# A change to a kernel

A Trainium2 kernel in raw Bass for eight cores. Each change is traced through the code before it is run; then its result is given, and at the end why.

## The inputs

From the reference program:

~~~python
D_MODEL = 1024
BATCH = 32
SEQ = 256
DEPTH = 2
DEC_BATCH = 4
DEC_SEQ = 1024
PAST_LEN = 256
GRID_W = 64
N_EVEN = (DEPTH + 1) // 2
N_ODD = DEPTH // 2
W_A = D_MODEL
SSM_GROUP = 16
G_A = W_A // SSM_GROUP
P_A = 64
DT_MIN = 1e-3
DT_MAX = 1e-1
DH = 64
H_B = D_MODEL // (2 * DH)
W_B = H_B * 2 * DH
QB = 128
ROPE_BASE = 10000.0
ROT_HALF = DH // 2
ROT_FREQS = DH // 4
E_IN = 2 * W_A + 4 * W_B
W_C = 2 * D_MODEL
NG_C = 8
GC_C = W_C // NG_C
ALPHA = (2 * DEPTH) ** 0.25
BETA = (8 * DEPTH) ** -0.25
LN_EPS = 1e-5
F32 = jnp.float32
def setup_inputs(seed: int = 0) -> dict:
    key = jax.random.key(seed)
    ks = jax.random.split(key, 40)
    def nrm(k, shape, s):
        return jax.random.normal(k, shape, F32) * s
    n_idx = jnp.arange(P_A, dtype=F32)
    return {
        'x_prompt': nrm(ks[0], (BATCH, SEQ, D_MODEL), 1.0),
        'x_sample': nrm(ks[1], (DEC_BATCH, DEC_SEQ, D_MODEL), 1.0),
        'cache_k': nrm(ks[2], (DEC_BATCH, N_EVEN, PAST_LEN, H_B, 2, DH), 1.0),
        'cache_v': nrm(ks[3], (DEC_BATCH, N_EVEN, PAST_LEN, H_B, 2 * DH), 1.0),
        'state_ssm_re': nrm(ks[4], (DEC_BATCH, N_EVEN, 2, G_A, P_A), 0.5),
        'state_ssm_im': nrm(ks[5], (DEC_BATCH, N_EVEN, 2, G_A, P_A), 0.5),
        'c': nrm(ks[6], (DEC_BATCH, D_MODEL), 1.0),
        'c_ctx': nrm(ks[7], (D_MODEL,), 1.0),
        'w_mod': nrm(ks[8], (DEPTH, D_MODEL, 3 * D_MODEL), D_MODEL ** -0.5),
        'b_mod': nrm(ks[9], (DEPTH, 3 * D_MODEL), 0.02),
        'ln_g': 1.0 + nrm(ks[10], (DEPTH, D_MODEL), 0.02),
        'ln_b': nrm(ks[11], (DEPTH, D_MODEL), 0.02),
        'w_in_e': nrm(ks[12], (N_EVEN, D_MODEL, E_IN), D_MODEL ** -0.5),
        'ssm_lam_re': -0.5 + nrm(ks[13], (N_EVEN, 2, G_A, P_A), 0.01),
        'ssm_lam_im': math.pi * n_idx + nrm(ks[14], (N_EVEN, 2, G_A, P_A), 0.01),
        'ssm_log_dt': jax.random.uniform(ks[15], (N_EVEN, 2, G_A), F32, math.log(DT_MIN), math.log(DT_MAX)),
        'ssm_b_re': nrm(ks[16], (N_EVEN, 2, G_A, P_A, SSM_GROUP), (2 * SSM_GROUP) ** -0.5),
        'ssm_b_im': nrm(ks[17], (N_EVEN, 2, G_A, P_A, SSM_GROUP), (2 * SSM_GROUP) ** -0.5),
        'ssm_c_re': nrm(ks[18], (N_EVEN, 2, G_A, SSM_GROUP, P_A), P_A ** -0.5),
        'ssm_c_im': nrm(ks[19], (N_EVEN, 2, G_A, SSM_GROUP, P_A), P_A ** -0.5),
        'ssm_d': nrm(ks[20], (N_EVEN, W_A), 1.0),
        'w_glu': nrm(ks[21], (N_EVEN, W_A, W_A), W_A ** -0.5),
        'b_glu': nrm(ks[22], (N_EVEN, W_A), 0.02),
        'lam_q1': nrm(ks[23], (N_EVEN, DH), 0.1),
        'lam_k1': nrm(ks[24], (N_EVEN, DH), 0.1),
        'lam_q2': nrm(ks[25], (N_EVEN, DH), 0.1),
        'lam_k2': nrm(ks[26], (N_EVEN, DH), 0.1),
        'subln_g': 1.0 + nrm(ks[27], (N_EVEN, 2 * DH), 0.02),
        'w_out_e': nrm(ks[28], (N_EVEN, W_A + W_B, D_MODEL), (W_A + W_B) ** -0.5 * BETA),
        'w_in_o': nrm(ks[29], (N_ODD, D_MODEL, 2 * W_C), D_MODEL ** -0.5),
        'w_fno': nrm(ks[30], (N_ODD, W_C, W_C), W_C ** -0.5),
        'b_fno': nrm(ks[31], (N_ODD, W_C), 0.02),
        'w_out_o': nrm(ks[32], (N_ODD, W_C, D_MODEL), W_C ** -0.5 * BETA),
    }
~~~

## The kernel

This version passes the check below. Parts that the changes do not touch are left out, as marked.

~~~python
import contextlib
import math
import numpy as np
import concourse.bass as bass
import concourse.mybir as mybir
from concourse.bass_utils import run_bass_kernel_spmd
F32 = mybir.dt.float32
BF16 = mybir.dt.bfloat16
ALU = mybir.AluOpType
AF = mybir.ActivationFunctionType
AX = mybir.AxisListType
NCORES = 8
# ... lines 13 to 28 left out
        self.seen = {}
    def up(self, *label):
        self.n += 1
        if label:
            self.sems.table[label] = (self.name, self.n)
        return self.sems.sem(self.name), 1
# ... lines 35 to 38 left out
    def wait_own(self):
        self.wait_val(self.name, self.n)
# ... lines 41 to 48 left out
    def up(self, slot, *label):
        self.sent[slot] = self.sent.get(slot, 0) + 16
        if label:
            self.sems.table[label] = ("d_" + slot, self.sent[slot])
        return self.sems.sem("d_" + slot), 16
    def wait_all(self, q):
        for slot, val in self.sent.items():
            q.wait_val("d_" + slot, val)
class Kern:
    def __init__(self, nc, dr, es, table):
        self.nc, self.dr, self.table = nc, dr, table
        def sb(name, shape, dt):
            return es.enter_context(nc.sbuf_tensor("m_" + name, shape, dt))
        self.H = sb("H", [128, 12288], BF16)
        self.U = sb("U", [128, 12288], BF16)
        self.X = sb("X", [128, 26624], BF16)
        self.Y = sb("Y", [128, 28672], BF16)
        self.wr = [sb(f"wr{i}", [128, 4096], BF16) for i in range(5)]
        self.stats = sb("stats", [128, 3, 2, 6], F32)
        self.mv = sb("mv", [128, 3, 2], F32)
        self.rstd = sb("rstd", [128, 3], F32)
        self.nmr = sb("nmr", [128, 3], F32)
        self.stats2 = sb("stats2", [128, 3, 2, 6], F32)
        self.mv2 = sb("mv2", [128, 3, 2], F32)
        self.rstd2 = sb("rstd2", [128, 3], F32)
        self.nmr2 = sb("nmr2", [128, 3], F32)
        self.identf = sb("identf", [128, 128], F32)
        self.identb = sb("identb", [128, 128], BF16)
        self.pswf = self.H[:, 0:256].bitcast(F32)
        self.pswb = sb("pswb", [128, 128], BF16)
        self.A8 = sb("A8", [128, 2, 64], F32)
        self.h0 = sb("h0", [128, 2, 64], F32)
        self.keep = sb("keep", [128, 1], F32)
        self.nlam = sb("nlam", [128, 1], F32)
        self.subg = sb("subg", [128, 1], F32)
        self.bglu = sb("bglu", [128, 8], F32)
        self.nz = sb("nz", [128, 2], F32)
        self.bfno = sb("bfno", [128, 16], F32)
        self.cc = sb("cc", [128, 8, 2], F32)
        self.sc = sb("sc", [128, 8, 2], BF16)
        self.mcol = sb("mcol", [128, 2, 2, 8, 2], F32)
        self.zz = sb("zz", [128, 2, 32, 3], F32)
        self.q12 = sb("q12", [128, 2, 2, 32, 3], F32)
        self.a8 = sb("a8", [128, 2, 2, 32, 3], F32)
        self.fo = [sb(f"fo{i}", [96, 128], F32) for i in range(2)]
        self.nmx = sb("nmx", [128, 4], F32)
        self.Z = sb("Z", [128, 2, 2, 12], F32)
        self.rz1 = sb("rz1", [128, 2], F32)
        self.cmb = sb("cmb", [128, 2], F32)
        self.dg = [sb(f"dg{i}", [128, 128], BF16) for i in range(2)]
        self.ssq = sb("ssq", [128, 2, 12], F32)
        self.w2 = sb("w2", [128, 12], F32)
        self.var = sb("var", [128, 12], F32)
        self.rs = sb("rs", [128, 12], F32)
        self.mhalf = sb("mhalf", [128, 12], F32)
        self.junk = sb("junk", [128, 128], BF16)
        self.maskF = sb("maskF", [128, 128], F32)
        self.maskB = sb("maskB", [128, 128], F32)
        self.Dcol = sb("Dcol", [128, 64], F32)
        self.lq = sb("lq", [128, 4, 64], F32)
        self.lsum = sb("lsum", [128, 2], F32)
        self.PS = es.enter_context(nc.psum_tensor("m_ps", [128, 4096], F32))
        H, U, X, Y = self.H, self.U, self.X, self.Y
        small = [0]
        def K1(n):
            small[0] += n
            return X[:, 24576 + small[0] - n:24576 + small[0]].bitcast(F32)
        self.hT = H[:].rearrange("p (k t) -> p k t", t=1536)
        self.ug = U[:].rearrange("p (g c) -> p g c", c=192)
        self.yb = U[:].rearrange("p (k t) -> p k t", t=1536)
        self.ucs = [U[:, i * 3072:(i + 1) * 3072].rearrange("p (t n) -> p t n", n=256) for i in range(2)]
        self.ucs2 = [U[:, i * 3072:(i + 1) * 3072].rearrange("p (t n) -> p t n", n=512) for i in range(2)]
        self.nyq = U[:, 6144:6240].rearrange("p (t g) -> p t g", g=8)
        self.fA = [U[:, 6400 + i * 1024:7424 + i * 1024].bitcast(F32) for i in range(2)]
        self.nyr = U[0:8, 8448:9984]
        self.xn = X[:, 0:12288].rearrange("p (t n) -> p t n", n=1024)
        self.sm = {n: K1(128) for n in ["dt", "ldr", "ldi", "c", "s", "mag", "e2", "t1", "t2", "t3", "t4", "den", "fr"]}
        self.sm.update({"am1": self.sm["dt"], "fi": self.sm["mag"], "half": self.sm["t4"]})
        self.xin = [X[:, 12288 + i * 2048:14336 + i * 2048].bitcast(F32) for i in range(4)]
        self.uaA = X[:, 0:4096].rearrange("p (g s m) -> p g s m", s=8, m=16)
        self.uaB = X[0:64, 4096:8192].rearrange("p (g s m) -> p g s m", s=8, m=16)
        self.Xp = X[:, 0:25344].bitcast(F32).rearrange("p (r g l k) -> p r g l k", r=2, g=32, l=6)
# ... lines 131 to 136 stand in the diff
        self.Pm = [[X[:, 16896 + (2 * i + m) * 1280:16896 + (2 * i + m + 1) * 1280] for m in range(2)] for i in range(2)]
        self.Osb = X[:, 22016:26624].bitcast(F32).rearrange("p (t e) -> p t e", e=128)
        self.xt = [X[:, 12288 + i * 2048:14336 + i * 2048].bitcast(F32) for i in range(2)]
        self.z = [X[:, 16384 + i * 2048:18432 + i * 2048].bitcast(F32) for i in range(3)]
        self.gate = X[:, 22528:26624].bitcast(F32).rearrange("p (c n) -> p c n", n=1024)
        self.mixedT = X[:, 0:24576].rearrange("p (k t) -> p k t", t=1536)
        self.zo = [X[:, 24576 + i * 1024:25600 + i * 1024].bitcast(F32) for i in range(2)]
        self.ropeC, self.ropeS = Y[:, 0:1024], Y[:, 1024:2048]
        self.ra = [Y[:, 2048 + i * 1024:2560 + i * 1024] for i in range(2)]
        self.rb = [Y[:, 2560 + i * 1024:3072 + i * 1024] for i in range(2)]
        self.gaT = Y[:, 0:12288].rearrange("p (k t) -> p k t", t=1536)
        self.tk1 = [X[:, 8192 + i * 1024:9216 + i * 1024].bitcast(F32) for i in range(6)]
        self.tk2 = [Y[:, 6144 + i * 1024:7168 + i * 1024].bitcast(F32) for i in range(6)]
        self.LR, self.LI, self.LDT = (K1(128) for _ in range(3))
        self.PP, self.PN = (X[:, 20480 + s * 2048:22528 + s * 2048].bitcast(F32).rearrange("p (k r g) -> p k r g", k=8, r=2) for s in range(2))
        self.T = [X[:, 14336 + i * 2048:16384 + i * 2048].bitcast(F32) for i in range(2)]
        self.T4 = self.T + [X[:, 18432 + i * 2048:20480 + i * 2048].bitcast(F32) for i in range(2)]
        self.PQ = [[X[:, 18432 + (4 * s + i) * 1024:19456 + (4 * s + i) * 1024].rearrange("p (g n) -> p g n", n=128) for i in range(4)] for s in range(2)]
        self.E = [[Y[:, 4096 + (2 * s + r) * 1024:5120 + (2 * s + r) * 1024].bitcast(F32).rearrange("p (g k) -> p g k", k=8) for r in range(2)] for s in range(2)]
        self.B = [Y[:, 8192 + r * 2048:10240 + r * 2048].bitcast(F32).rearrange("p (g m) -> p g m", m=16) for r in range(2)]
        self.Cc = [Y[:, 19456 + r * 2048:21504 + r * 2048].bitcast(F32).rearrange("p (g m) -> p g m", m=16) for r in range(2)]
        self.Mop = Y[:, 23552:24576].rearrange("p (g n) -> p g n", n=128)
        self.Wop = Y[:, 17408:19456].rearrange("p (g r n) -> p g r n", g=8, r=2)
        self.Wb = [Y[:, 12288 + i * 1024:13312 + i * 1024].rearrange("p (g r n) -> p g r n", g=4, r=2) for i in range(2)]
        self.Mv = [Y[:, 14336 + i * 1536:14848 + i * 1536].rearrange("p (g n) -> p g n", n=128) for i in range(2)]
        self.Qv = [Y[:, 14848 + i * 1536:15872 + i * 1536].rearrange("p (g r n) -> p g r n", g=4, r=2) for i in range(2)]
        self.Sb = [Y[:, 17408 + i * 1536:18944 + i * 1536].rearrange("p (r g c) -> p r g c", r=2, g=4) for i in range(2)]
        self.Sb6 = [Y[:, 17408 + i * 1536:18944 + i * 1536].rearrange("p (r g a c) -> p r g a c", r=2, g=4, a=6) for i in range(2)]
        self.gaA = [Y[:, 20480 + i * 2048:21504 + i * 2048].rearrange("p (j n) -> p j n", n=128) for i in range(2)]
        self.gaB = [Y[0:64, 21504 + i * 2048:22528 + i * 2048].rearrange("p (j n) -> p j n", n=128) for i in range(2)]
        self.fm = [Y[:, 24576 + i * 1536:26112 + i * 1536] for i in range(2)]
        self.mrow0 = [Y[0:2, c:c + 1024].bitcast(F32) for c in (12288, 13312, 14336, 15360, 16384, 27648)]
        self.mrow1 = [Y[0:2, 17408 + i * 1024:18432 + i * 1024].bitcast(F32) for i in range(2)]
        self.AT = [Y[:, 21504 + i * 1280:22784 + i * 1280].rearrange("p (t n) -> p t n", n=128) for i in range(2)]
        self.gz = [Y[:, 24064 + i * 1536:25600 + i * 1536] for i in range(2)]
        self.ob = Y[:, 27136:28672].rearrange("p (t e) -> p t e", e=128)
        self.CL = Y[:, 0:8192].rearrange("p (t n) -> p t n", n=1024)
        self.SL = Y[:, 8192:16384].rearrange("p (t n) -> p t n", n=1024)
        self.C2 = Y[:, 16384:16896].rearrange("p (t n) -> p t n", n=256)
        self.S2 = Y[:, 16896:17408].rearrange("p (t n) -> p t n", n=256)
        self.uT = [Y[:, 21504 + i * 3072:24576 + i * 3072].rearrange("p (k t) -> p k t", t=1536) for i in range(2)]
        self.cs256 = Y[:, 27648:28160].rearrange("p (k n) -> p k n", n=256)
        self.yo = Y[:, 0:24576].rearrange("p (k t) -> p k t", t=1536)
        self.lng = [Y[:, 17408:19456].bitcast(F32), Y[:, 24576:26624].bitcast(F32)]
        self.lnb = [Y[:, 19456:21504].bitcast(F32), Y[:, 26624:28672].bitcast(F32)]
    def bank(self, b, n=1):
        return self.PS[:, 512 * b:512 * (b + n)]
    def bankb(self, b):
        return self.PS[:, 512 * b:512 * (b + 1)].bitcast(BF16)
    def mrow(self, l, n):
        return self.mrow1[n % 2] if l else self.mrow0[n]
    def bk(self, *lab):
        return self.table.get(("bank",) + lab, 0)
    def wview(self, lab, kt, n):
        i = self.table.get(("slot",) + lab, 0)
        return self.wr[i][:, 0:kt * n].rearrange("p (k n) -> p k n", n=n)
NU = 96
QK = [(kind, h, tb) for kind in "qk" for h in range(8) for tb in range(3)]
def rope_no(kind, h, tb):
    return 16 * "qk".index(kind) + 2 * h + tb
def rounds(kind):
    return [(0, 6, 0, 2)] if kind else [(0, 6, 0, 4), (1, 7, 4, 4), (2, 6, 8, 2)]
def unit(i):
    h, t = divmod(i, 12)
    return h, t, int(t >= 8)
def seg_of(b, n):
    s = (12 * n) % 18
    return [(0, 12, 6), (6, 0, 6)] if s == 12 else [(0, s, 12)]
def pe_program(q, e, K):
    frees = {b: [] for b in range(8)}
    def take(*banks):
        for b in banks:
            for lab in frees[b]:
                q.wait_ge(*lab)
    turn = [0]
    def bank3(*lab):
        b = turn[0] % 3
        turn[0] += 1
        K.table[("bank",) + lab] = b
        take(b)
# ... lines 217 to 256 left out
        e.matmul(K.bank(3), lhsT=K.identb[:], rhs=K.ra[r % 2], start=True, stop=False)
        e.matmul(K.bank(3), lhsT=K.pswb[:], rhs=K.rb[r % 2], start=False, stop=True).then_inc(*q.up("rot", r))
# ... lines 259 to 278 left out
        P, I, R, N = K.PQ[gq % 2]
# ... lines 280 to 339 left out
    def s5_x(h, blk):
        q.wait_ge("Wb", h, blk)
        for pair in range(2):
            for ri in range(2):
# ... lines 344 to 349 left out
                mm.then_inc(*q.up("X", h, blk, pair, ri))
# ... lines 351 to 364 left out
        frees[4] = [("gaA", h, blk)]
        take(5)
        for gl in range(4):
            gr = 32 * h + 4 * blk + gl
            po = K.bank(5)[0:64, gl * 128:(gl + 1) * 128]
            e.matmul(po, lhsT=K.ug[:, gr, 0:64], rhs=Mv[:, gl, :], start=True, stop=False)
            e.matmul(po, lhsT=Sb[:, 0, gl, 0:64], rhs=Qv[:, gl, 0, :], start=False, stop=False)
            mm = e.matmul(po, lhsT=Sb[:, 1, gl, 0:64], rhs=Qv[:, gl, 1, :], start=False, stop=True)
        mm.then_inc(*q.up("YB", h, blk))
        frees[5] = [("gaB", h, blk)]
    def ga_t(h, k4):
        kt = 4 * h + k4
        q.wait_ge("gaA", h, 2 * k4 + 1)
        q.wait_ge("gaB", h, 2 * k4 + 1)
        take(6)
        for j in range(8):
            mm = e.transpose(K.bankb(6)[:, j * 128:(j + 1) * 128], K.gaA[kt % 2][:, j, :], K.identb[:])
        mm.then_inc(*q.up("gaTtA", kt))
        frees[6] = [("gaTA", kt)]
        take(7)
        for j in range(8):
            mm = e.transpose(K.bankb(7)[:, j * 64:(j + 1) * 64], K.gaB[kt % 2][:, j, :], K.identb[0:64, 0:64])
        mm.then_inc(*q.up("gaTtB", kt))
        frees[7] = [("gaTB", kt)]
    def tok(kind, n2, tt):
        wv = K.wview(("w" + kind, n2), 8, 512)
        q.wait_ge("w" + kind, n2)
        b = bank3("tok", kind, n2, tt)
        for kt in range(8):
            mm = e.matmul(K.bank(b), lhsT=K.hT[:, kt, tt * 128:(tt + 1) * 128], rhs=wv[:, kt, :], start=(kt == 0), stop=(kt == 7))
        mm.then_inc(*q.up("tokm", kind, n2, tt))
        frees[b] = [("tok", kind, n2, tt)]
    def zproj(kind):
        for f in range(8):
            wv = K.wview(("w" + kind, f // 4), 8, 512)
            q.wait_ge("w" + kind, f // 4)
            for tb in range(3):
                b = (3 * f + tb) % 4
                take(b)
                for kt in range(8):
                    mm = e.matmul(K.bank(b), lhsT=wv[:, kt, (f % 4) * 128:(f % 4 + 1) * 128], rhs=K.hT[:, kt, tb * 512:(tb + 1) * 512],
                                  start=(kt == 0), stop=(kt == 7))
                mm.then_inc(*q.up("zm", kind, f, tb))
                frees[b] = [("zv", kind, f, tb)]
    def fin_t(h):
        q.wait_ge("scan", h)
        for ri in range(2):
            for tr in range(2):
                i = 2 * ri + tr
                b = 6 + i % 2
                take(b)
                e.transpose(K.bank(b)[0:96, 0:128], K.Xq[:, ri, 96 * tr:96 * tr + 96, 32], K.identf[:]).then_inc(*q.up("finT", h, i))
                frees[b] = [("fo", h, i)]
    def glu():
        for kt in range(8):
            q.wait_ge("gaTA", kt)
            q.wait_ge("gaTB", kt)
        for ot in range(8):
            wg = K.wview(("wglu", ot // 4), 8, 512)
            q.wait_ge("wglu", ot // 4)
            for tb in range(3):
                i = 3 * ot + tb
                b = i % 4
                take(b)
                for kt in range(8):
                    mm = e.matmul(K.bank(b), lhsT=wg[:, kt, (ot % 4) * 128:(ot % 4 + 1) * 128], rhs=K.gaT[:, kt, tb * 512:(tb + 1) * 512],
                                  start=(kt == 0), stop=(kt == 7))
                mm.then_inc(*q.up("glu", i))
                frees[b] = [("gsig", i)]
    def attn():
        def scores(i, m):
            h, t, kind = unit(i)
            Qt, Kt = K.Qt[h % 2][m], K.Kt[h % 2][m]
            take(3 * m, 3 * m + 1, 3 * m + 2)
            if t == 0:
                q.wait_ge("Q", h, m)
                q.wait_ge("K", h, m)
                q.wait_ge("Kc", h, m)
                if h < 2:
                    q.wait_ge("mask", h, m)
# ... lines 445 to 454 stand in the diff
        def a_t(i):
            h, t, kind = unit(i)
            q.wait_ge("dg", i)
            for r, b, k0, n in rounds(kind):
                take(b)
                for k in range(n):
                    ks = slice((k0 + k) * 128, (k0 + k + 1) * 128)
                    po = K.bank(b)[:, k * 128:(k + 1) * 128]
                    e.matmul(po, lhsT=K.Pm[i % 2][0][:, ks], rhs=K.identb[:], start=True, stop=False)
                    mm = e.matmul(po, lhsT=K.Pm[i % 2][1][:, ks], rhs=K.dg[i % 2][:], start=False, stop=True)
                mm.then_inc(*q.up("AT", i, r))
                frees[b] = [("ATv", i, r)]
        def pv(i):
            h, t, kind = unit(i)
            if t == 0:
                q.wait_ge("V", h)
                q.wait_ge("Vc", h)
            take(6)
            po = K.bank(6)[:, 384:512]
            tiles = [10 + 2 * ((t - 8) // 2), 11 + 2 * ((t - 8) // 2)] if kind else range(10)
            for k, vt in enumerate(tiles):
                if k % 4 == 0:
                    q.wait_ge("ATv", i, k // 4)
                mm = e.matmul(po, lhsT=K.AT[i % 2][:, k, :], rhs=K.V[h % 2][:, vt, :], start=(k == 0), stop=(k == len(tiles) - 1))
            mm.then_inc(*q.up("pv", i))
            frees[6] = [("O", i)]
        def yb_t(h, r):
            q.wait_ge("ob", h)
            take(7)
            for k in range(4):
                mm = e.transpose(K.bankb(7)[:, k * 128:(k + 1) * 128], K.ob[:, 4 * r + k, :], K.identb[:])
            mm.then_inc(*q.up("ybT", h, r))
            frees[7] = [("yb", h, r)]
        scores(0, 0)
        scores(0, 1)
        for i in range(NU + 8):
            if i + 1 < NU:
                scores(i + 1, 0)
            if 1 <= i <= NU:
                a_t(i - 1)
            if i + 1 < NU:
                scores(i + 1, 1)
            if 1 <= i <= NU:
                pv(i - 1)
            h, o = divmod(i, 12)
            if h >= 1 and 4 <= o <= 6:
                yb_t(h - 1, o - 4)
            if 1 <= h <= 6 and o == 8:
                mod_row(1, h - 1, 7)
            if 1 <= h <= 4 and o == 10:
                mod_col(1, h - 1, 7)
    def outp(l):
        if l == 0:
            for i in range(24):
                q.wait_ge("ya", i)
            for h in range(8):
                for r in range(3):
                    q.wait_ge("yb", h, r)
        else:
            for i in range(48):
                q.wait_ge("fy", i)
        for tt in range(12):
            p = 2 * (tt % 3)
            take(p, p + 1)
            for half in range(2):
                for kt in range(16):
                    wv = K.wview(("wo", l, kt // 4), 4, 1024)
                    q.wait_ge("wo", l, kt // 4)
                    y = K.yo[:, kt, :] if l else K.hT[:, kt, :] if kt < 8 else K.yb[:, kt - 8, :]
                    mm = e.matmul(K.bank(p + half), lhsT=y[:, tt * 128:(tt + 1) * 128], rhs=wv[:, kt % 4, half * 512:(half + 1) * 512],
                                  start=(kt == 0), stop=(kt == 15))
            mm.then_inc(*q.up("om", l, tt))
            frees[p] = frees[p + 1] = [("zg", l, tt)]
    def fourier():
        def up(fg):
            wv = K.wview(("wuo", fg // 2), 8, 512)
            q.wait_ge("wuo", fg // 2)
            for k2 in range(2):
                c0 = (fg % 2) * 256 + k2 * 128
                for tb in range(3):
                    b = (3 * k2 + tb) % 2
                    take(b)
                    for kt in range(8):
                        mm = e.matmul(K.bank(b), lhsT=wv[:, kt, c0:c0 + 128], rhs=K.hT[:, kt, tb * 512:(tb + 1) * 512], start=(kt == 0), stop=(kt == 7))
                    mm.then_inc(*q.up("fu", fg, k2, tb))
                    frees[b] = [("uT", fg, k2, tb)]
# ... lines 541 to 653 left out
def act_program(q, e, K):
# ... lines 655 to 733 left out
    def prep_tables():
        S = K.sm
# ... lines 736 to 741 left out
        e.activation(out=S["c"], in_=S["half"], func=AF.Sin).then_inc(*q.up("c0"))
# ... lines 743 to 751 left out
    def xf(h, blk):
        for pair in range(2):
            for ri in range(2):
                q.wait_ge("X", h, blk, pair, ri)
# ... lines 756 to 781 left out
    def gelu(h, blk):
        kt = 4 * h + blk // 2
        c0 = (blk % 2) * 64
# ... lines 785 to 787 left out
        for nm, b, pn, ga in (("A", 4, 128, K.gaA), ("B", 5, 64, K.gaB)):
            q.wait_ge("Y" + nm, h, blk)
            e.activation(out=ga[kt % 2][:, :, c0:c0 + 64].rearrange("q j (g n) -> q g j n", n=16),
# ... lines 791 to 872 left out
        def up(fg):
            if fg == 0:
                q.wait_ge("om", 0, 11)
            elif fg >= 2:
                q.wait_ge("fcs", fg - 2, 5)
            for k2 in range(2):
                for tb in range(3):
                    q.wait_ge("fu", fg, k2, tb)
                    copy(K.uT[fg % 2][:, k2, tb * 512:(tb + 1) * 512], K.bank((3 * k2 + tb) % 2), "uT", fg, k2, tb)
# ... lines 882 to 961 left out
def dve_program(q, e, K):
# ... lines 963 to 1010 left out
    def prep_small():
        S = K.sm
# ... lines 1013 to 1024 left out
        e.reduce_sum(out=K.lsum[:], in_=lprod, axis=AX.X).then_inc(*q.up("lsum"))
        q.wait_ge("lexp")
        e.scalar_tensor_tensor(out=K.nlam[:], in0=K.lsum[:, 1:2], scalar=-0.2, in1=K.lsum[:, 0:1], op0=ALU.add, op1=ALU.subtract).then_inc(*q.up("nlamv"))
        q.wait_ge("c0")
# ... lines 1029 to 1069 left out
        S = K.sm
# ... lines 1071 to 1161 left out
    def xb(h, blk):
        for pair in range(2):
            for ri in range(2):
                q.wait_ge("X", h, blk, pair, ri)
# ... lines 1166 to 1231 left out
    def attn():
        def mx(i, m):
# ... lines 1234 to 1238 left out
            e.reduce_max(out=K.nmx[:, c:c + 1], in_=K.bank(3 * m, 3)[:, 0:256 if kind else 1280], axis=AX.X, negate=True).then_inc(*q.up("nm", i, m))
# ... lines 1240 to 1379 left out
    ln_out(0)
    first_stage()
    for i in range(18, 24):
        q.wait_ge("tkw", i)
    q.wait_ge("ugTA", 7)
    q.wait_ge("ugTB", 7)
    q.wait_ge("sQ", 7)
    for blk in range(8):
        xb(0, blk)
    scan(0)
    for blk in range(9):
        if blk < 8:
            sb_b(0, blk)
        if blk >= 1:
            if blk == 1:
                q.wait_ge("finT", 0, 3)
            q.wait_own()
            xb(1, blk - 1)
            if blk % 2 == 0:
                ga_t(0, blk // 2 - 1)
    scan(1)
    for blk in range(9):
        if blk < 8:
            sb_b(1, blk)
        if blk >= 2 and blk % 2 == 0:
            ga_t(1, blk // 2 - 1)
    glu()
    attn()
    outp(0)
    ln_out(1)
    fourier()
    fno()
    outp(1)
def pool_program(q, e, K, dma):
    dr = K.dr
    held = [None] * 5
    count = [0]
    def load(lab, src, kt, n, done):
        i = count[0] % 5
        count[0] += 1
        K.table[("slot",) + lab] = i
        if held[i]:
            q.wait_ge(*held[i])
        e.dma_start(out=K.wr[i][:, 0:kt * n], in_=src).then_inc(*dma.up(f"wr{i}", *lab))
        held[i] = done
    def caches(h):
        for m in range(2):
            if h >= 2:
                q.wait_ge("S", 12 * (h - 2) + 11, m)
            e.dma_start(out=K.Kt[h % 2][m][0:64, 0:256], in_=dr["cache_k"][h, m]).then_inc(*dma.up(f"Kc{h % 2}{m}", "Kc", h, m))
        if h >= 2:
            q.wait_ge("pv", 12 * (h - 2) + 11)
        e.dma_start(out=K.V[h % 2][:, 0:2, :], in_=dr["cache_v"][h]).then_inc(*dma.up(f"Vc{h % 2}", "Vc", h))
    e.memset(K.mhalf[:], -0.5).then_inc(*q.up("mhalf"))
    for n in range(4):
        load(("wmod", 0, n), dr["wmod"][0, n], 8, 512, ("mod", 0, n))
    load(("wq", 0), dr["win_e"][4], 8, 512, ("qk", "q", 3, 2))
    e.dma_start(out=K.ropeC, in_=dr["ropeC"]).then_inc(*dma.up("ropeC", "ropeC"))
    e.dma_start(out=K.ropeS, in_=dr["ropeS"]).then_inc(*dma.up("ropeS", "ropeS"))
    load(("wu", 0), dr["win_e"][0], 8, 512, ("um", 0, 7, 1))
    load(("wq", 1), dr["win_e"][5], 8, 512, ("qk", "q", 7, 2))
    load(("wu", 1), dr["win_e"][1], 8, 512, ("um", 1, 7, 1))
    for n in (4, 5):
        load(("wmod", 0, n), dr["wmod"][0, n], 8, 512, ("mod", 0, n))
    for n in range(2):
        load(("wk", n), dr["win_e"][6 + n], 8, 512, ("tokm", "k", n, 11))
    for n in range(2):
        load(("wv", n), dr["win_e"][8 + n], 8, 512, ("tokm", "v", n, 11))
    for n in range(2):
        load(("wzb", n), dr["win_e"][10 + n], 8, 512, ("zm", "zb", 4 * n + 3, 2))
    load(("wza", 0), dr["win_e"][2], 8, 512, ("zm", "za", 3, 2))
    for n in range(2):
        for tt in range(12):
            i = 24 + 12 * n + tt
            q.wait_ge("tok", "v", n, tt)
            e.dma_start(out=dr["vs"][4 * n:4 * n + 4, :, tt, :].rearrange("h p e -> p h e"),
                        in_=K.tk2[i % 6].rearrange("p (h e) -> p h e", e=128)).then_inc(*dma.up(f"vs{i % 6}", "vsw", i))
    load(("wza", 1), dr["win_e"][3], 8, 512, ("zm", "za", 7, 2))
    for n in range(2):
        load(("wglu", n), dr["wglu"][n], 8, 512, ("glu", 12 * n + 11))
# ... lines 1460 to 1465 stand in the diff
            e.dma_start(out=K.Kt[i][m][64:68, 0:1280], in_=dr["kmask"]).then_inc(*dma.up(f"mask{i}{m}", "mask", i, m))
    caches(0)
    caches(1)
    for n in range(3):
        load(("wmod", 1, n), dr["wmod"][1, n], 8, 512, ("mod", 1, n))
    q.wait_ge("glu", 23)
    q.wait_ge("ya", 23)
    for n in range(3, 5):
        load(("wmod", 1, n), dr["wmod"][1, n], 8, 512, ("mod", 1, n))
    e.dma_start(out=K.C2, in_=dr["c2"].rearrange("p (t n) -> p t n", n=256)).then_inc(*dma.up("C2", "C2"))
    e.dma_start(out=K.S2, in_=dr["s2"].rearrange("p (t n) -> p t n", n=256)).then_inc(*dma.up("S2", "S2"))
    e.dma_start(out=K.CL, in_=dr["cl"].rearrange("p (t n) -> p t n", n=1024)).then_inc(*dma.up("CL", "CL"))
    e.dma_start(out=K.SL, in_=dr["sl"].rearrange("p (t n) -> p t n", n=1024)).then_inc(*dma.up("SL", "SL"))
    for h in range(8):
        q.wait_ge("var", h)
        q.wait_ge("mhalf")
        if h:
            q.wait_ge("ob", h - 1)
        e.tensor_tensor(out=K.rs[:], in0=K.var[:], in1=K.mhalf[:], op=ALU.pow).then_inc(*q.up("rs", h))
        if h < 6:
            caches(h + 2)
        if h == 1:
            load(("wmod", 1, 5), dr["wmod"][1, 5], 8, 512, ("mod", 1, 5))
        elif 2 <= h <= 5:
            load(("wo", 0, h - 2), dr["wout_e"][h - 2], 4, 1024, ("om", 0, 11))
        elif h == 6:
            load(("wuo", 0), dr["win_o"][0], 8, 512, ("fu", 1, 1, 2))
    q.wait_ge("om", 0, 11)
    e.dma_start(out=K.cs256, in_=dr["cs256"].rearrange("p (k n) -> p k n", n=256)).then_inc(*dma.up("cs256", "cs256"))
    for n in range(1, 4):
        load(("wuo", n), dr["win_o"][n], 8, 512, ("fu", 2 * n + 1, 1, 2))
    for n in range(4):
        load(("wzo", n), dr["win_o"][4 + n], 8, 512, ("zom", 12 * n + 11))
        for i in (2 * n, 2 * n + 1):
            load(("wf", i), dr["wfno"][i], 16, 256, ("fnm", 6 * i + 5))
    for k in range(4):
        load(("wo", 1, k), dr["wout_o"][k], 4, 1024, ("om", 1, 11))
def sp_program(q, e, K, dma):
    dr = K.dr
    def w_op(h, blk):
        if blk >= 2:
            q.wait_ge("X", h, blk - 2, 1, 1)
        elif h:
            q.wait_ge("X", 0, 6 + blk, 1, 1)
        gr = 32 * h + 4 * blk
        q.wait_ge("sW", gr // 8)
        e.dma_start(out=K.Wb[blk % 2], in_=dr["s_opW"][:, gr:gr + 4]).then_inc(*dma.up(f"Wb{blk % 2}", "Wb", h, blk))
    def mq_op(h, blk):
        if blk >= 2:
            q.wait_ge("YB", h, blk - 2)
        elif h:
            q.wait_ge("YB", 0, 6 + blk)
        gr = 32 * h + 4 * blk
        q.wait_ge("sM", gr // 8)
        q.wait_ge("sQ", gr // 8)
        e.dma_start(out=K.Mv[blk % 2], in_=dr["s_opM"][:, gr:gr + 4]).then_inc(*dma.up(f"MQ{blk % 2}"))
        e.dma_start(out=K.Qv[blk % 2], in_=dr["s_opQ"][:, gr:gr + 4]).then_inc(*dma.up(f"MQ{blk % 2}", "MQ", h, blk))
    def fm_out(s, dst):
        q.wait_ge("fm", s)
        e.dma_start(out=dst, in_=K.fm[s % 2]).then_inc(*dma.up(f"fm{s % 2}", "fmw", s))
    def fin_out(h):
        for i in range(4):
            q.wait_ge("fo", h, i)
            e.dma_start(out=dr["fout"][h, i // 2, i % 2], in_=K.fo[i % 2][:]).then_inc(*dma.up(f"fo{i % 2}", "fow", h, i))
    def bmod(l, n):
        if l and n >= 2:
            q.wait_ge("mcolT", l, n - 2)
        elif l:
            q.wait_ge("YB", 1, 7)
        e.dma_start(out=K.mrow(l, n), in_=dr["bmod"][l, n * 512:(n + 1) * 512].partition_broadcast(2)).then_inc(*dma.up(f"bmod{n % 2 if l else n}", "bmod", l, n))
    def gate_row(l, n):
        q.wait_ge("modv", l, n)
        e.dma_start(out=dr["gs"][l][:, (n - 4) * 512:(n - 3) * 512], in_=K.mrow(l, n)).then_inc(*dma.up(f"gw{n}", "gw", l, n))
    def head(h):
        if h < 2:
            q.wait_ge("SbF", 1, 7)
            q.wait_ge("SbB", 1, 7)
            for s in range(8 * 2):
                q.wait_ge("fmw", s)
        for m in range(2):
            if h >= 2:
                q.wait_ge("S", 12 * (h - 2) + 11, m)
            e.dma_start(out=K.Qt[h % 2][m][0:64, :], in_=dr["qs"][h, 64 * m:64 * m + 64]).then_inc(*dma.up(f"Q{h % 2}{m}", "Q", h, m))
            e.dma_start(out=K.Kt[h % 2][m][0:64, 256:1792], in_=dr["ks"][h, 64 * m:64 * m + 64]).then_inc(*dma.up(f"K{h % 2}{m}", "K", h, m))
# ... lines 1550 to 1633 left out
    for gq in range(8):
# ... lines 1635 to 1637 left out
        for s in (2 * gq, 2 * gq + 1):
            fm_out(s, dr["ks" if s >= 8 else "qs"][s % 8])
# ... lines 1640 to 1724 left out
def build_once(table):
# ... lines 1726 to 1736 left out
    dr["qs"] = nc.dram_tensor("qs", [8, 128, 1536], BF16).ap()
# ... lines 1738 to 1757 left out
                    pool_program(Prog(e, sems, "pool_done"), e, K, dma)
# ... lines 1759 to 1805 left out
    same = (POS1[:, None] // L == POS1[None, :] // L) / np.sqrt(L)
# ... lines 1807 to 1848 left out
        one = xs[b] if b is not None else xp[seqs[1:5]].reshape(1024, 1024)
        two = [xp[seqs[0]][POS2], xp[seqs[-1]][POS2]]
# ... lines 1851 to 1896 left out
~~~

## The check

Each version is built for the chip and then run in the instruction-level simulator with its race detector on. The run must end, and the outputs must be finite and agree with the reference within bounds. A version can fail by a data race, a semaphore race, a deadlock, NaN or inf, wrong values, a read of memory that it has not written, or a refusal by the build. The simulator fills memory that was never written with NaN and refuses most reads of bytes that still belong to an earlier tile.

## Change 1, to the kernel above

~~~diff
--- before.py
+++ after.py
@@ -131,6 +131,7 @@
         self.Xq = X[:, 0:25344].bitcast(F32).rearrange("p (r a k) -> p r a k", r=2, k=33)
         self.za = [X[:, 22016 + i * 1536:23552 + i * 1536] for i in range(2)]
         self.tmp = [X[:, 16896 + i * 1024:17920 + i * 1024].bitcast(F32) for i in range(4)]
+        self.QK0 = X[64:128, 0:13312].bitcast(F32)
         self.Qt = [[X[:, (2 * i + m) * 1536:(2 * i + m + 1) * 1536] for m in range(2)] for i in range(2)]
         self.Kt = [[X[:, 6144 + (2 * i + m) * 1792:6144 + (2 * i + m + 1) * 1792] for m in range(2)] for i in range(2)]
         self.V = [X[:, 13312 + i * 1792:13312 + (i + 1) * 1792].rearrange("p (t e) -> p t e", e=128) for i in range(2)]
@@ -445,10 +446,10 @@
             qs = slice(t * 128, (t + 1) * 128)
             if kind == 0:
                 for (c0, n) in ((0, 512), (512, 512), (1024, 256)):
-                    mm = e.matmul(K.bank(3 * m, 3)[:, c0:c0 + n], lhsT=Qt[0:68, qs], rhs=Kt[0:68, c0:c0 + n], start=True, stop=True)
+                    mm = e.matmul(K.bank(3 * m, 3)[:, c0:c0 + n], lhsT=Qt[:, qs], rhs=Kt[:, c0:c0 + n], start=True, stop=True)
             else:
                 c0 = 1280 + 256 * ((t - 8) // 2)
-                mm = e.matmul(K.bank(3 * m)[:, 0:256], lhsT=Qt[0:64, qs], rhs=Kt[0:64, c0:c0 + 256], start=True, stop=True)
+                mm = e.matmul(K.bank(3 * m)[:, 0:256], lhsT=Qt[:, qs], rhs=Kt[:, c0:c0 + 256], start=True, stop=True)
             mm.then_inc(*q.up("S", i, m))
             for b in range(3 * m, 3 * m + 3):
                 frees[b] = [("ex", i, m)]
@@ -1460,6 +1461,9 @@
     for blk in range(1):
         q.wait_ge("SbF", 1, 7)
         q.wait_ge("SbB", 1, 7)
+    q.wait_own()
+    e.memset(K.QK0, 0.0).then_inc(*q.up())
+    q.wait_own()
     for i in range(2):
         for m in range(2):
             e.dma_start(out=K.Qt[i][m][64:68, 0:1024], in_=dr["qmask"]).then_inc(*dma.up(f"mask{i}{m}"))
~~~

### Trace

1. The diff, hunk by hunk.
 - `Kern`: new view `self.QK0 = X[64:128, 0:13312].bitcast(F32)`, 64 partitions by 6656 fp32, no new allocation.
 - PE `scores`: the operands go from `[0:68]` (kind 0) and `[0:64]` (kind 1) to all 128 rows of `Qt` and `Kt`; banks 3m to 3m+2 and the output columns are unchanged.
 - Pool: `q.wait_own()`, a memset of `QK0` with an unlabelled `q.up()`, and another `q.wait_own()`, before the mask DMAs.

2. Extent of the view. `Qt` holds four regions of 1536, so columns 0 to 6144. `Kt` holds four of 1792 from 6144, ending at 6144 + 7168 = 13312. `V` starts at 13312. The memset covers the upper halves of all eight buffers exactly and does not touch V, `Pm` (16896) or `Osb` (22016). The start is element-aligned and 13312 is even. The target is SBUF, so Pool may write it.

3. Does every new row read by PE hold a defined value? For kind 0 at unit 0, `lhsT=Qt[:, 0:128]`: rows 0:64 come from the `qs` DMA, rows 64:68 from `qmask`, rows 68:128 from the memset. `Kt` columns 0:1280 have cache and `ks` in rows 0:64, `kmask` in 64:68, zero below. The added products are 0 times 0. For kind 1, t = 8 to 11 reads Qt columns 1024:1536 and Kt columns 1280:1536 or 1536:1792. `qmask` stops at 1024 and `kmask` at 1280, so rows 64:128 are all zero there, and the sum equals the former 64-row sum. The values stay the same.

4. Is the memset ordered before those reads? PE at t == 0 and h < 2 has `q.wait_ge("mask", h, m)`. That label belongs to the second mask DMA of each (i, m), which Pool issues after the second `wait_own`, hence after the memset's increment. Units 0 and 12 take these waits for both buffers. For h = 2 and up, reloads go only to `[0:64]` rows, so zeros and masks persist to h = 7; every later PE read follows in program order.

5. Memset against mask DMA: both write rows 64:68. `wait_own` waits for `pool_done` to reach `self.n`, which includes the memset. Here n goes from 1 (`mhalf`) to 2. The Trainium skill (GPSIMD Engine Reference) warns that consecutive Pool instructions are no barrier between its cores and a semaphore wait is needed; the wait is present. Later `("rs", h)` labels take their numbers from `self.n`, so they shift by one together with their waiters.

6. Memset against earlier users of X. `Xp`/`Xq` span 0:25344, so the scan state lies underneath. Pool has waited for `("SbF", 1, 7)` and `("SbB", 1, 7)`, the last scan-state copies, and these engines' earlier copies precede them; the skill gives ACT and DVE queues as strict FIFO. `fin_t(1)` also reads `Xq` at k = 32 on all partitions. Where PE issues it is left out. Its footprint inside the new range is fp32 indices 32, 65 and so on up to 6656; the mask DMAs already overwrite such columns in rows 64:68 (Qt[0][0] covers fp32 0 to 512, Kt[1][1] covers 5760 to 6400), touching transposes 0, 1 and 2. Transpose 3 starts at 6336 + 96·33 = 9504, outside. So the new write meets the same transposes as the mask writes, behind the same waits, and adds no instruction to order.

7. Other occupants between that point and attention: `za` begins at 22016, `tmp` at 16896, and `gaT`, `gaA`, `fm` and `AT` are in Y. `tk1` (8192 to 14336) belongs to the token stage, which precedes the scans. SP's `head(0)` and `head(1)` may run beside the memset but write `Qt` and `Kt` only in partitions 0:64, disjoint from 64:128. `caches(0)` follows on Pool's own queue.

8. Is a later write of X now too early for the taller reads? `xt[0]` at 12288:14336 overlaps Kt[1][1], but the same matmul already read rows 0:64 of those columns; the instruction and its `S` increment are unchanged, so an order against it covers the new rows.

9. Could the added waits hang? The first `wait_own` needs only `mhalf`, the second only the memset, which has no further dependence. Contraction 128 with output 128 by 512 stays inside the array and one bank.

10. Weighing: the riskiest new access is the memset over former scan state, closed by the `SbF`/`SbB` waits, and its readers are closed by the `mask` wait. The one unprinted point is the place of `fin_t(1)`, already shared with the mask DMAs. The forecast is that the version passes.

Verdict before the run: it passes the check (chance of passing: 92 in 100).

### Result

The version passed the check. It also gave the right result on a Trainium2 chip.

## Why change 1 passed

A near version failed with a data race:

~~~text
RaceCondition: Serialization hazard (Pool instruction with Q7 core 4 writing SBUF partitions 64-79 then Pool instruction with Q7 core 0 writing SBUF partitions 64-79): the earlier instruction is Pool instruction #5 and engine Pool is only synchronized with Pool instructions through #4 when the current instruction issues; two Q7 cores both reading, or both writing, the same 16 SBUF partitions at the same time can corrupt data and hang the Pool engine (seen on trn2 hardware). Make the Pool engine wait for the earlier instruction's completion before it issues the current one.
Earlier instruction:
[cut]
~~~

From that version to this one:

~~~diff
--- before.py
+++ after.py
@@ -1462,4 +1462,5 @@
         q.wait_ge("SbF", 1, 7)
         q.wait_ge("SbB", 1, 7)
+    q.wait_own()
     e.memset(K.QK0, 0.0).then_inc(*q.up())
     q.wait_own()
~~~

Most exposed is the new memset beside the only earlier Pool compute instruction printed, `e.memset(K.mhalf[:], -0.5)`. `mhalf` is `[128, 12]` and starts at partition 0, so core 4 writes partitions 64-79. `QK0` is `X[64:128, 0:13312]` and starts at partition 64, so core 0 writes 64-79. The bytes differ, but two cores work on the same 16 partitions. The message states the rule: two cores both writing the same 16 partitions at once can corrupt data and hang the engine, so Pool must wait for the earlier instruction's completion.

The near version differs only in lacking the first `q.wait_own()`. Its message names core 4 then core 0 on partitions 64-79; the earlier one, instruction #5, is likely the `mhalf` memset. The many DMA issues and `q.wait_ge` waits between them do not confirm that memset's completion. `wait_own` waits on Pool's own semaphore up to `self.n`, which is 1 there.

The second `q.wait_own()` orders the zeros before the mask DMAs into rows 64:68, and PE's `q.wait_ge("mask", h, m)` carries that to `scores`. Rows that no mask fills add 0 times 0.

The trace in hindsight. Step 5 came closest: it counted `mhalf` as 1 and cited the Pool warning, but applied it to the memset against the mask DMAs. No step compared the start partitions, 0 for `mhalf` and 64 for `QK0`, so the hazard that the first wait closes was missed; step 9 noted only that this wait "needs only `mhalf`".

False: step 10, "The one unprinted point is the place of `fin_t(1)`". The increments behind `SbF` and `SbB` are also left out, and step 6 rested on them.

The result settles for the simulated run that the memset over `Xq` does not race with the final transposes.

To carry over. When a Pool compute instruction is added with a start partition other than that of the Pool instruction before it, map each one's cores from its own start and check for a completion wait between them, even where their bytes are disjoint.
